# A change to a kernel

A Trainium2 kernel in Tile for eight cores. Each change is traced through the code before it is run; then its result is given, and at the end why.

## The inputs

From the reference program:

~~~python
D_MODEL = 1024
BATCH = 1
SEQ = 256
DEPTH = 1
N_HEADS_A = 8
HEAD_DIM_A = 64
WIDTH_A = N_HEADS_A * HEAD_DIM_A
KV_RANK = 256
N_HEADS_IDX = 8
HEAD_DIM_IDX = 64
TOPK_MAX = 256
Q_BLOCK = 128
N_BUCKETS = 32
MAX_DISTANCE = 128
N_HEADS_M = 4
HEAD_DIM_M = 128
WIDTH_M = N_HEADS_M * HEAD_DIM_M
CONV_WIDTH = 4
CHUNK = 64
N_GROUPS = 4
EXPERTS_PER_GROUP = 4
N_EXPERTS = N_GROUPS * EXPERTS_PER_GROUP
TOP_K_EXP = 2
D_EXPERT = 512
LN_EPS = 1e-5
ALPHA = (2.0 * DEPTH) ** 0.25
BETA = (8.0 * DEPTH) ** -0.25
IN_SPLITS = (
    WIDTH_A,
    KV_RANK,
    N_HEADS_IDX * HEAD_DIM_IDX,
    HEAD_DIM_IDX,
    N_HEADS_IDX,
    2 * WIDTH_M,
    WIDTH_M,
    N_HEADS_M,
    N_HEADS_M,
    WIDTH_M,
    D_MODEL,
    D_MODEL,
)
D_IN = sum(IN_SPLITS)
kernel_name = "hybrid_dsa_mlstm_hmoe_deepnorm"
_drawn_inputs = setup_float32
def setup_float32(seed: int = 0) -> dict:
    key = jax.random.key(0)
    ks = jax.random.split(key, 26)
    n = lambda k, shape, s: jax.random.normal(k, shape, jnp.float32) * s
    L = DEPTH
    return {
        "x": n(ks[0], (BATCH, SEQ, D_MODEL), 1.0),
        "w_in": n(ks[1], (L, D_MODEL, D_IN), D_MODEL ** -0.5),
        "conv_w": n(ks[2], (L, CONV_WIDTH, 2 * WIDTH_M), CONV_WIDTH ** -0.5),
        "conv_b": n(ks[3], (L, 2 * WIDTH_M), 0.02),
        "kv_norm_g": 1.0 + n(ks[4], (L, KV_RANK), 0.02),
        "w_uk": n(ks[5], (L, KV_RANK, N_HEADS_A, HEAD_DIM_A), KV_RANK ** -0.5),
        "w_uv": n(ks[6], (L, KV_RANK, N_HEADS_A, HEAD_DIM_A), KV_RANK ** -0.5),
        "rel_bias": n(ks[7], (N_BUCKETS, N_HEADS_A), 0.5),
        "b_i": n(ks[8], (L, N_HEADS_M), 0.1),
        "b_f": jnp.linspace(3.0, 6.0, N_HEADS_M, dtype=jnp.float32)[None, :] + n(ks[9], (L, N_HEADS_M), 0.1),
        "mh_norm_g": 1.0 + n(ks[10], (L, N_HEADS_M, HEAD_DIM_M), 0.02),
        "w_up_a": n(ks[11], (L, WIDTH_A, D_MODEL), WIDTH_A ** -0.5),
        "w_up_m": n(ks[12], (L, WIDTH_M, D_MODEL), WIDTH_M ** -0.5),
        "w_out": n(ks[13], (L, D_MODEL, D_MODEL), BETA * D_MODEL ** -0.5),
        "ln1_g": 1.0 + n(ks[14], (L, D_MODEL), 0.02),
        "ln1_b": n(ks[15], (L, D_MODEL), 0.02),
        "w_grp": n(ks[16], (L, D_MODEL, N_GROUPS), D_MODEL ** -0.5),
        "b_grp": n(ks[17], (L, N_GROUPS), 0.01),
        "w_rt": n(ks[18], (L, D_MODEL, N_EXPERTS), D_MODEL ** -0.5),
        "b_rt": n(ks[19], (L, N_EXPERTS), 0.01),
        "w_gate": n(ks[20], (L, N_EXPERTS, D_MODEL, D_EXPERT), D_MODEL ** -0.5),
        "w_up": n(ks[21], (L, N_EXPERTS, D_MODEL, D_EXPERT), D_MODEL ** -0.5),
        "w_down": n(ks[22], (L, N_EXPERTS, D_EXPERT, D_MODEL), BETA * D_EXPERT ** -0.5),
        "ln2_g": 1.0 + n(ks[23], (L, D_MODEL), 0.02),
        "ln2_b": n(ks[24], (L, D_MODEL), 0.02),
    }
def setup_float32(seed=0):
    import zlib
    import numpy as np
    out = dict(_drawn_inputs(seed))
    spreads = {}
    factors = {'conv_b': 6.664,
     'kv_norm_g': 8.0,
     'b_i': 64.0,
     'mh_norm_g': 31.042,
     'b_grp': 25.476,
     'b_rt': 31.262,
     'ln2_g': 8.467,
     'ln2_b': 8.276}
    for name, (base, spread) in spreads.items():
        noise = np.random.default_rng([zlib.crc32(name.encode()), seed]).standard_normal(out[name].shape)
        drawn = base * np.exp(spread * noise) if base else spread * noise
        out[name] = jnp.asarray(drawn.astype(out[name].dtype))
    for name, factor in factors.items():
        out[name] = (out[name] * factor).astype(out[name].dtype)
    return out
def setup_inputs():
    return {k: jnp.asarray(v).astype(jnp.bfloat16) for k, v in setup_float32(0).items()}
~~~

## The kernel

This version passes the check below. Parts that the changes do not touch are left out, as marked.

~~~python
import math
import numpy as np
import concourse.bass as bass
from concourse import mybir
BF = mybir.dt.bfloat16
F32 = mybir.dt.float32
AF = mybir.ActivationFunctionType
OP = mybir.AluOpType
AX = mybir.AxisListType
RG = [list(range(8))]
ALPHA = 2.0 ** 0.25
EPS = 1e-5
A_HI = 1.1875
A_LO = ALPHA - A_HI
NEG = -1e30
def input_shard_spec():
    eight = ("core_a", "core_b", "hbm")
    return {
        "w_gate": (None, eight, None, None),
        "w_up": (None, eight, None, None),
        "w_down": (None, eight, None, None),
        "w_up_a": (None, None, eight),
        "w_up_m": (None, None, eight),
        "w_out": (None, eight, None),
    }
def _buckets():
    d = np.arange(256)
    ratio = np.log(np.maximum(d, 1).astype(np.float32) / np.float32(16)) / np.float32(math.log(8))
    large = np.minimum(16 + (ratio * np.float32(16)).astype(np.int32), 31)
    return np.where(d < 16, d, large)
def kernel(tc, ins, outs):
    nc = tc.nc
    V, S, G, T, SY = nc.vector, nc.scalar, nc.gpsimd, nc.tensor, nc.sync
# ... lines 34 to 53 left out
    rtab = nc.dram_tensor("rtab", [8, 512], BF)
    from contextlib import ExitStack
    with ExitStack() as es:
        sb = es.enter_context(tc.sbuf_pool(name="sb", bufs=1))
        tmp = es.enter_context(tc.sbuf_pool(name="tmp", bufs=2))
        ps = es.enter_context(tc.psum_pool(name="ps", bufs=8))
        def P(shape, dt=F32, name="bank"):
            return ps.tile(shape, dt, name=name, tag="bank")
        SP = mybir.EngineType.SP
        ET = mybir.EngineType
        es.enter_context(tc.manual_schedule(engines={SP}))
        fr = ExitStack()
        fr.enter_context(tc.manual_schedule(engines={ET.PE, ET.DVE, ET.Activation, ET.Pool}))
        xin = sb.tile([128, 2, 1024], BF, name="xin")
        S.dma_start(out=xin[:, 1, :], in_=x[128:256, :])
        SY.dma_start(out=xin[:, 0, :], in_=x[0:128, :])
        wki = sb.tile([128, 8, 72], BF, name="wki")
        S.dma_start(out=wki[:], in_=w_in[:, :, 1280:1352])
        wqi = sb.tile([128, 8, 512], BF, name="wqi")
        SY.dma_start(out=wqi[:, 0:4], in_=w_in[:, 0:4, 768:1280])
        SY.dma_start(out=wqi[:, 4:8], in_=w_in[:, 4:8, 768:1280])
        wif = sb.tile([128, 8, 2, 4], BF, name="wif")
        S.dma_start(out=wif[:], in_=w_in[:, :, 2888:2896].rearrange("p k (g n) -> p k g n", g=2))
        cft = sb.tile([128, 160], F32, name="cft")
        SY.dma_start(out=cft[:], in_=cf[:, :])
        relb = sb.tile([32, 8], BF, name="relb")
        S.dma_start(out=relb[:], in_=ins["rel_bias"][:, :])
        cbt = sb.tile([128, 576], BF, name="cbt")
        oht = sb.tile([32, 256], BF, name="oht")
        G.dma_start(out=oht[:], in_=ohd[:, :])
        G.dma_start(out=cbt[:], in_=cb[:, :])
        cw, cbias = {}, {}
        bif = sb.tile([128, 2], BF, name="bif")
        for nm, base in (("q", 0), ("k", 512)):
            cw[nm] = sb.tile([128, 4], BF, name="cw" + nm)
            cbias[nm] = sb.tile([1, 128], BF, name="cbias" + nm)
        pid = SY.partition_id()
        head = SY.snap(pid // 2)
        cmt = sb.tile([32, 256], F32, name="cmt")
        SY.dma_start(out=cmt[:], in_=cmd[bass.ds(pid * 32, 32), :])
        wck = sb.tile([128, 8, 256], BF, name="wck")
        SY.dma_start(out=wck[:], in_=w_in[:, :, 512:768])
        SY.dma_start(out=bif[:, 0:1], in_=ins["b_i"][0:1, bass.ds(head, 1)].partition_broadcast(128))
        SY.dma_start(out=bif[:, 1:2], in_=ins["b_f"][0:1, bass.ds(head, 1)].partition_broadcast(128))
        wml = {nm: sb.tile([128, 8, 128], BF, name="wml" + nm) for nm in "qkvo"}
        mbase = dict(q=1352, k=1864, v=2376, o=2896)
        def ld_ml(nm):
            SY.dma_start(out=wml[nm][:], in_=w_in[:, :, bass.ds(head * 128 + mbase[nm], 128)])
        ld_ml("q")
        for nm, base in (("q", 0), ("k", 512)):
# ... lines 104 to 106 left out
        kg = sb.tile([128, 2], BF, name="kg")
        SY.dma_start(out=kg[:], in_=ins["kv_norm_g"][0].rearrange("(a p) -> p a", p=128))
        wuk = sb.tile([128, 2, 512], BF, name="wuk")
        SY.dma_start(out=wuk[:], in_=ins["w_uk"][0].rearrange("(a p) h d -> p a (h d)", p=128))
        wqa = sb.tile([128, 8, 512], BF, name="wqa")
        SY.dma_start(out=wqa[:], in_=w_in[:, :, 0:512])
        ld_ml("v")
        wuv = sb.tile([128, 2, 512], BF, name="wuv")
        SY.dma_start(out=wuv[:], in_=ins["w_uv"][0].rearrange("(a p) h d -> p a (h d)", p=128))
        wrm = sb.tile([128, 512], BF, name="wrm")
        V.memset(wrm[:], 0.0)
        onesf = sb.tile([128, 128], F32, name="onesf")
        V.memset(onesf[:], 1.0)
        pidV = V.partition_id()
        parV = V.snap(pidV % 2)
        idt = sb.tile([128, 128], BF, name="idt")
        G.memset(idt[:], 1.0)
        G.affine_select(out=idt[:], in_=idt[:], pattern=[[-1, 128]], compare_op=OP.is_equal, fill=0.0, base=0, channel_multiplier=1)
        idb = idt[:]
        dum = sb.tile([128, 2], F32, name="dum")
# ... lines 127 to 129 left out
        iota = sb.tile([128, 256], BF, name="iota")
        G.iota(iota[:], pattern=[[1, 256]], base=1, channel_multiplier=0, allow_small_or_imprecise_dtypes=True)
        mhalf = sb.tile([128, 2], F32, name="mhalf")
        G.memset(mhalf[:], -0.5)
        inve = sb.tile([128, 2], F32, name="inve")
        G.memset(inve[:], math.exp(-1.0))
        epsr = sb.tile([1, 2], F32, name="epsr")
        G.memset(epsr[:, 0:1], 0.0)
        G.memset(epsr[:, 1:2], EPS)
        one1 = sb.tile([1, 256], F32, name="one1")
        G.memset(one1[:], 1.0)
        oneb = sb.tile([1, 256], BF, name="oneb")
        G.memset(oneb[:], 1.0)
        vt = sb.tile([128, 2, 129], BF, name="vt")
        G.memset(vt[:, :, 128:129], 1.0)
        tab = sb.tile([8, 512], BF, name="tab")
        G.memset(tab[:, 256:512], NEG)
        trit = sb.tile([128, 128], F32, name="trit")
        G.affine_select(out=trit[:], in_=onesf[:], pattern=[[1, 128]], compare_op=OP.is_ge, fill=0.0, base=0, channel_multiplier=-1)
        idft = sb.tile([128, 128], F32, name="idft")
        G.tensor_copy(idft[:], idt[:])
        mskD = sb.tile([128, 128], BF, name="mskD")
        G.memset(mskD[:], 0.0)
        G.affine_select(out=mskD[:], in_=mskD[:], pattern=[[1, 128]], compare_op=OP.is_ge, fill=NEG, base=0, channel_multiplier=-1)
# ... lines 154 to 162 left out
        def warm(n):
            p = P([128, 512], name="warm")
            for i in range(n):
                T.matmul(p[:], lhsT=wrm[:, 0:128], rhs=wrm[:], start=True, stop=True)
        warm(5)
        xT = sb.tile([128, 8, 256], BF, name="xT")
        for a in range(2):
# ... lines 170 to 174 left out
        xTo = sb.tile([128, 8, 32], BF, name="xTo")
# ... lines 176 to 181 left out
        kh = sb.tile([128, 256], BF, name="kh")
        kl = sb.tile([128, 256], BF, name="kl")
        S.copy(out=kh[:], in_=pk[:])
        V.tensor_tensor(out=kl[:], in0=pk[:], in1=kh[:], op=OP.subtract)
# ... lines 186 to 189 left out
        wsel = sb.tile([128, 2], F32, name="wsel")
        S.copy(out=wsel[:], in_=pw[:])
# ... lines 192 to 195 left out
        qh = sb.tile([128, 4, 32], BF, name="qh")
        ql = sb.tile([128, 4, 32], BF, name="ql")
        V.tensor_copy(qh[:], pq[:])
        V.tensor_tensor(out=ql[:], in0=pq[:], in1=qh[:], op=OP.subtract)
        wifs = sb.tile([128, 8, 2], BF, name="wifs")
        G.tensor_copy(wifs[:], wif[:, :, :, bass.ds(hidG, 1)].rearrange("p k g o -> p k (g o)"))
        bifF = sb.tile([128, 2], F32, name="bifF")
# ... lines 203 to 209 left out
        ig = sb.tile([128, 2], F32, name="ig")
        fg = sb.tile([128, 2], F32, name="fg")
        fa = sb.tile([128, 2], F32, name="fa")
        lf = sb.tile([128, 2], F32, name="lf")
# ... lines 214 to 216 left out
        G.tensor_tensor(out=fa[:], in0=inve[:], in1=fa[:], op=OP.pow)
        G.tensor_scalar(out=lf[:], in0=fg[:], scalar1=0.0, scalar2=None, op0=OP.min)
        S.copy(out=tab[:, 0:256], in_=ptab[:])
        S.dma_start(out=rtab[:, :], in_=tab[:])
        biasr = sb.tile([128, 2, 256], BF, name="biasr")
# ... lines 222 to 225 left out
        mg = sb.tile([128, 1], BF, name="mg")
        SY.dma_start(out=mg[:], in_=ins["mh_norm_g"][0, bass.ds(head, 1), :].rearrange("o p -> p o"))
        ld_ml("o")
        wg_ = {}
        for nm, base in (("a", 3408), ("m", 4432)):
            wg_[nm] = sb.tile([128, 8, 128], BF, name="wgt" + nm)
            SY.dma_start(out=wg_[nm][:], in_=w_in[:, :, bass.ds(pid * 128 + base, 128)])
        wua = sb.tile([128, 4, 128], BF, name="wua")
        SY.dma_start(out=wua[:], in_=ins["w_up_a"][0].rearrange("(k p) n -> p k n", p=128))
        wum = sb.tile([128, 4, 128], BF, name="wum")
        SY.dma_start(out=wum[:], in_=ins["w_up_m"][0].rearrange("(k p) n -> p k n", p=128))
        wout = sb.tile([128, 1024], BF, name="wout")
        SY.dma_start(out=wout[:], in_=ins["w_out"][0])
        xo4 = sb.tile([128, 256], BF, name="xo4")
        xr = x[bass.ds(pid * 32, 32), :]
        SY.dma_start(out=xo4[:], in_=bass.AP(xr.tensor, xr.offset, [[256, 4], [1024, 32], [1, 256]], runtime_checks=xr.runtime_checks))
        lnp = {}
        wge = sb.tile([128, 2, 8, 512], BF, name="wge")
        wue = sb.tile([128, 2, 8, 512], BF, name="wue")
        wde = sb.tile([128, 2, 4, 1024], BF, name="wde")
        def ld_ln(nm):
            lnp[nm] = sb.tile([128, 256], BF, name=nm)
            row = ins[nm][0:1, :]
            SY.dma_start(out=lnp[nm][:], in_=bass.AP(row.tensor, row.offset, [[256, 4], [0, 32], [1, 256]]))
        w_src = {"g": ("w_gate", wge, 4), "u": ("w_up", wue, 4), "d": ("w_down", wde, 2)}
        def ld_half(nm, e, h, dep=None):
            src, dst, n = w_src[nm]
            k0 = n * h
            if dep is not None:
                G.tensor_copy(dst[0:1, e, k0, 0:1], dep)
            SY.dma_start(out=dst[:, e, k0:k0 + n], in_=ins[src][0, e, 128 * k0:128 * (k0 + n), :].rearrange("(k p) n -> p k n", p=128))
        ld_ln("ln1_g")
        ld_ln("ln1_b")
        wrt = sb.tile([128, 8, 20], BF, name="wrt")
        SY.dma_start(out=wrt[:, :, 0:4], in_=ins["w_grp"][0].rearrange("(k p) n -> p k n", p=128))
        SY.dma_start(out=wrt[:, :, 4:20], in_=ins["w_rt"][0].rearrange("(k p) n -> p k n", p=128))
        brt = sb.tile([1, 20], BF, name="brt")
        SY.dma_start(out=brt[:, 0:4], in_=ins["b_grp"][0:1, :])
        SY.dma_start(out=brt[:, 4:20], in_=ins["b_rt"][0:1, :])
        ld_half("g", 0, 0)
        rw = sb.tile([128, 2, 256], F32, name="rw")
# ... lines 267 to 277 left out
        sc = sb.tile([32, 256], F32, name="sc")
        V.tensor_tensor(out=sc[:], in0=pscore[:], in1=cmt[:], op=OP.add)
        S.activation(fa[:], fa[:], AF.Ln, bias=onesf[:, 0:1])
        G.tensor_tensor(out=lf[:], in0=fa[:], in1=lf[:], op=OP.subtract)
        S.activation(dum[:, 1:2], onesf[:, 0:1], AF.Exp)
        wk_ = sb.tile([32, 256], F32, name="wk_")
        m8 = sb.tile([32, 8], F32, name="m8")
        def topk_step(i):
            src = sc if i == 0 else wk_
            V.max(m8[:], src[:])
            V.match_replace(wk_[:], m8[:], src[:], -3e38)
        cn = sb.tile([128, 2, 256], BF, name="cn")
        ssq = sb.tile([128, 2], F32, name="ssq")
        rst = sb.tile([128, 2], F32, name="rst")
        junk = sb.tile([128, 256], BF, name="junk")
        pF = P([128, 2])
        pc = P([128, 2, 256])
        nF = sb.tile([128, 2], F32, name="nF")
        gc = sb.tile([128, 2], F32, name="gc")
        pgr = P([1, 256])
        grow = sb.tile([1, 256], F32, name="grow")
        nmrow = sb.tile([1, 256], BF, name="nmrow")
        dg, cbf, u, pvs, pus = {}, {}, {}, {}, {}
        def conv_tables(nm):
            dg[nm] = sb.tile([128, 4, 128], BF, name="dg" + nm)
            G.tensor_tensor(out=dg[nm][:], in0=idb.unsqueeze(1).to_broadcast([128, 4, 128]),
                            in1=cw[nm][:].unsqueeze(2).to_broadcast([128, 4, 128]), op=OP.mult)
        def pc_half(a):
            for k in range(8):
                T.matmul(pc[:, a, :], lhsT=xT[:, k, 128 * a:128 * a + 128], rhs=wck[:, k, :], start=k == 0, stop=k == 7)
        def project(nm):
            pus[nm] = P([128, 256])
            for k in range(8):
                T.matmul(pus[nm][:], lhsT=wml[nm][:, k, :], rhs=xT[:, k, :], start=k == 0, stop=k == 7)
# ... lines 312 to 315 left out
        S.copy(out=nF[:], in_=pF[:])
        G.tensor_tensor(out=gc[:], in0=ig[:], in1=nF[:], op=OP.add)
# ... lines 318 to 323 left out
        S.mul(out=grow[:], in_=pgr[:], mul=-1.0)
        G.tensor_scalar(out=rst[:], in0=ssq[:], scalar1=1.0 / 256, scalar2=EPS, op0=OP.mult, op1=OP.add)
        G.tensor_tensor(out=rst[:], in0=rst[:], in1=mhalf[:], op=OP.pow)
        for i in range(4):
            topk_step(i)
        V.tensor_tensor_scan(out=nmrow[:], data0=one1[:], data1=grow[:], initial=0.0, op0=OP.mult, op1=OP.min)
        kgf = sb.tile([128, 2], F32, name="kgf")
        G.tensor_copy(kgf[:], kg[:])
        mgf = sb.tile([128, 1], F32, name="mgf")
        negr = sb.tile([32, 128], BF, name="negr")
        G.tensor_scalar(out=negr[:], in0=repb, scalar1=NEG, scalar2=None, op0=OP.mult)
        project("q")
        u["q"] = sb.tile([128, 256], BF, name="uq")
        S.copy(out=u["q"][:], in_=pus["q"][:])
# ... lines 338 to 340 left out
        u["k"] = sb.tile([128, 256], BF, name="uk")
        S.copy(out=u["k"][:], in_=pus["k"][:])
        pct = P([128, 2, 256], BF)
        def conv(nm):
            pvs[nm] = P([128, 256])
            T.matmul(pvs[nm][:], lhsT=cbias[nm][:], rhs=oneb[:], start=True, stop=False)
            for j in (3, 2, 1, 0):
                sh = 3 - j
                T.matmul(pvs[nm][:, sh:256], lhsT=dg[nm][:, j, :], rhs=u[nm][:, 0:256 - sh], start=False, stop=j == 0)
# ... lines 350 to 354 left out
        cT = sb.tile([128, 2, 256], BF, name="cT")
        for r in range(2):
            S.activation(cT[:, r, :], pct[:, r, :], AF.Copy, scale=kgf[:, r:r + 1])
        qk, th = {}, {}
        for nm in "qk":
            th[nm] = sb.tile([128, 256], F32, name="th" + nm)
            qk[nm] = sb.tile([128, 256], BF, name="qk" + nm)
            S.activation(th[nm][:], pvs[nm][:], AF.Tanh, scale=0.5)
        KT = sb.tile([128, 4, 256], BF, name="KT")
# ... lines 364 to 370 left out
        qa = sb.tile([128, 4, 32], BF, name="qa")
# ... lines 372 to 375 left out
        S.mul(out=qa[:], in_=pqa[:], mul=0.125)
# ... lines 377 to 385 left out
        msk = sb.tile([32, 256], BF, name="msk")
        V.tensor_tensor(out=msk[:], in0=wk_[:], in1=sc[:], op=OP.is_equal)
        for nm in "qk":
            V.scalar_tensor_tensor(out=qk[nm][:], in0=th[nm][:], scalar=1.0, in1=pvs[nm][:], op0=OP.add, op1=OP.mult)
        PT = sb.tile([128, 2, 2, 128], BF, name="PT")
        snda = sb.tile([128, 128], BF, name="snda")
        sndh = sb.tile([128, 128], BF, name="sndh")
        pls, mxs, pes, dens, pns = [], [], [], [], []
        for g in range(2):
# ... lines 395 to 401 left out
            mxs.append(sb.tile([128, 1], F32, name=f"mx{g}"))
            pes.append(sb.tile([128, 256], BF, name=f"pe{g}"))
            dens.append(sb.tile([128, 1], F32, name=f"den{g}"))
            pns.append(sb.tile([128, 256], BF, name=f"pn{g}"))
# ... lines 406 to 408 left out
        Dm = sb.tile([128, 384], F32, name="Dm")
        S.activation(Dm[:, 0:256], pD[:, 0:256], AF.Exp, bias=gc[:, 0:1])
        S.activation(Dm[:, 256:384], pD[:, 256:384], AF.Exp, bias=gc[:, 1:2])
        flo = sb.tile([128, 2], F32, name="flo")
# ... lines 413 to 417 left out
        G.tensor_tensor(out=flo[:], in0=flo[:], in1=flo[:], op=OP.mult)
        G.tensor_scalar(out=mgf[:], in0=mg[:], scalar1=0.5, scalar2=None, op0=OP.mult)
        VV = sb.tile([128, 2, 512], BF, name="VV")
# ... lines 421 to 430 left out
        S.copy(out=vt[:, :, 0:128], in_=pv_[:])
        SD = sb.tile([128, 384], BF, name="SD")
# ... lines 433 to 455 left out
        rca = sb.tile([128, 8, 128], BF, name="rca")
        rch = sb.tile([128, 8, 128], BF, name="rch")
        def gather(src, dst, body=None):
            with tc.collective(replica_groups=RG, shared_outs=[dst[:]], sems=1) as cc:
                (sem,) = cc.sems
                if body is not None:
                    body()
                inc = cc.remote_dma_broadcast_einops(dst[:], src[:], remote_sem=sem, repeat="R p f -> S p R f")
                cc.wait_inc(sem, inc, acquire=[dst[:]])
        gather(snda, rca)
        st = sb.tile([128, 8], F32, name="st")
        S.copy(out=st[:, 2:4], in_=pN[:, :, 128])
        for a in range(2):
            S.activation(junk[:, 0:128], pN[:, a, 0:128], AF.Square, scale=128 ** -0.5, accum_out=st[:, a:a + 1])
        V.tensor_tensor(out=st[:, 2:4], in0=st[:, 2:4], in1=st[:, 2:4], op=OP.mult)
        V.tensor_tensor(out=st[:, 2:4], in0=st[:, 2:4], in1=flo[:], op=OP.max)
        V.scalar_tensor_tensor(out=st[:, 4:6], in0=st[:, 2:4], scalar=EPS, in1=st[:, 0:2], op0=OP.mult, op1=OP.add)
        G.tensor_tensor(out=st[:, 6:8], in0=st[:, 4:6], in1=mhalf[:], op=OP.pow)
        sg = {}
        def gate_proj(nm):
            p = P([128, 2, 8, 16])
            for k in range(8):
                T.matmul(p[:].rearrange("p a s u -> p s a u"), lhsT=wg_[nm][:, k, :], rhs=xT[:, k, :].rearrange("p (s a u) -> p s a u", s=8, a=2),
                         start=k == 0, stop=k == 7)
            sg[nm] = sb.tile([128, 2, 8, 16], F32, name="sg" + nm)
            return p
        def readout():
# ... lines 483 to 485 left out
            so = sb.tile([128, 256], F32, name="so")
            S.activation(so[:], p[:], AF.Tanh, scale=0.5)
            hn = sb.tile([128, 2, 128], BF, name="hn")
# ... lines 489 to 495 left out
            hT = sb.tile([128, 256], F32, name="hT")
# ... lines 497 to 500 left out
        ld_half("g", 0, 1, dep=rch[0:1, 7, 0:1])
# ... lines 502 to 508 left out
        ya = sb.tile([128, 2, 8, 16], BF, name="ya")
        ym = sb.tile([128, 2, 8, 16], BF, name="ym")
        V.scalar_tensor_tensor(out=ya[:], in0=sg["a"][:], scalar=1.0, in1=pa[:], op0=OP.add, op1=OP.mult)
        mo = sb.tile([128, 2, 1024], BF, name="mo")
# ... lines 513 to 521 left out
        V.scalar_tensor_tensor(out=ym[:], in0=sg["m"][:], scalar=1.0, in1=pmm[:], op0=OP.add, op1=OP.mult)
        for a in range(2):
            for c2 in range(2):
# ... lines 525 to 528 left out
                else:
                    V.tensor_scalar(out=S_out, in0=pmo[a, c2][:], scalar1=0.5, scalar2=None, op0=OP.mult)
        def exchange_rows(src, res, name):
            pr_ = P([128, 256])
            for i, (d, r) in enumerate(res):
                T.matmul(pr_[:], lhsT=d[:], rhs=r[:], start=i == 0, stop=False, skip_group_check=True)
            dst = sb.tile([128, 2, 1024], BF, name=name)
            with tc.collective(replica_groups=RG, shared_outs=[dst[:]], sems=1) as cc:
                (sem,) = cc.sems
                inc = cc.remote_dma_broadcast_einops(dst[:], src[:], remote_sem=sem, rearrange="R (S u) a f -> S (R u) a f")
                cc.wait_inc(sem, inc, acquire=[dst[:]])
            for a in range(2):
                for q in range(4):
                    T.matmul(pr_[32 * q:32 * q + 32, :], lhsT=redb[:, a, :], rhs=dst[:, a, 256 * q:256 * q + 256], start=False, stop=a == 1, skip_group_check=True)
            return pr_, dst
        ahi = sb.tile([128, 128], BF, name="ahi")
        alo = sb.tile([128, 128], BF, name="alo")
        G.tensor_scalar(out=ahi[:], in0=idb, scalar1=A_HI, scalar2=None, op0=OP.mult)
        G.tensor_scalar(out=alo[:], in0=idb, scalar1=A_LO, scalar2=None, op0=OP.mult)
        pmix, pmix_in = exchange_rows(mo, ((ahi, xo4), (alo, xo4)), "min_")
        def layer_norm(z, g, b, name):
            zs = sb.tile([128, 256], F32, name=name + "z")
            s2 = sb.tile([128, 2], F32, name=name + "s2")
            pst = P([128, 2])
            T.matmul(pst[:], lhsT=onesf[0:1, :], rhs=epsr[:], start=True, stop=False)
            V.tensor_scalar(out=zs[:], in0=z[:], scalar1=1.0, scalar2=0.0, op0=OP.mult, op1=OP.add, accum_out=s2[:, 0:1])
            S.activation(junk[:], z[:], AF.Square, accum_out=s2[:, 1:2])
            T.matmul(pst[:], lhsT=grpf, rhs=s2[:], start=False, stop=True)
            mv = sb.tile([128, 4], F32, name=name + "mv")
            V.tensor_copy(mv[:, 0:2], pst[:])
            V.scalar_tensor_tensor(out=mv[:, 2:3], in0=mv[:, 0:1], scalar=mv[:, 0:1], in1=mv[:, 1:2], op0=OP.mult, op1=OP.subtract, reverse1=True)
            G.tensor_tensor(out=mv[:, 3:4], in0=mv[:, 2:3], in1=mhalf[:, 0:1], op=OP.pow)
            xn = sb.tile([128, 256], F32, name=name + "xn")
            V.scalar_tensor_tensor(out=xn[:], in0=zs[:], scalar=mv[:, 0:1], in1=g[:], op0=OP.subtract, op1=OP.mult)
            o = sb.tile([128, 256], BF, name=name + "o")
            V.scalar_tensor_tensor(out=o[:], in0=xn[:], scalar=mv[:, 3:4], in1=b[:], op0=OP.mult, op1=OP.add)
            return o, xn, mv
# ... lines 566 to 569 left out
        xall = sb.tile([128, 8, 256], BF, name="xall")
# ... lines 571 to 574 left out
        x1To = sb.tile([128, 2, 128], BF, name="x1To")
# ... lines 576 to 583 left out
        rl = sb.tile([128, 20], F32, name="rl")
        V.tensor_copy(rl[:], pr[:])
        rs = sb.tile([128, 8], F32, name="rs")
        V.tensor_reduce(out=rs[:, 1:2], in_=rl[:, 0:4], axis=AX.X, op=OP.max, negate=True)
        ge = sb.tile([128, 4], F32, name="ge")
        S.activation(ge[:], rl[:, 0:4], AF.Exp, bias=rs[:, 1:2], accum_out=rs[:, 2:3])
        gm = sb.tile([128, 4], F32, name="gm")
        V.tensor_scalar(out=gm[:], in0=rl[:, 0:4], scalar1=rs[:, 1:2], scalar2=0.0, op0=OP.add, op1=OP.is_lt)
        el = sb.tile([128, 4, 4], F32, name="el")
        V.scalar_tensor_tensor(out=el[:], in0=gm[:].unsqueeze(2).to_broadcast([128, 4, 4]), scalar=NEG,
                               in1=rl[:, 4:20].rearrange("p (a b) -> p a b", a=4), op0=OP.mult, op1=OP.add)
        t8 = sb.tile([128, 8], F32, name="t8")
# ... lines 596 to 603 left out
        c0 = sb.tile([128, 16], F32, name="c0")
        c1 = sb.tile([128, 16], F32, name="c1")
        V.tensor_scalar(out=c0[:], in0=elf, scalar1=t8[:, 0:1], scalar2=rs[:, 5:6], op0=OP.is_equal, op1=OP.mult)
        V.tensor_scalar(out=c1[:], in0=elf, scalar1=t8[:, 1:2], scalar2=rs[:, 6:7], op0=OP.is_equal, op1=OP.mult)
        comb = sb.tile([128, 16], BF, name="comb")
        V.tensor_tensor(out=comb[:], in0=c0[:], in1=c1[:], op=OP.add)
        call = sb.tile([128, 8, 16], BF, name="call")
        gather(comb, call)
        x1f = sb.tile([128, 256], F32, name="x1f")
        V.scalar_tensor_tensor(out=x1f[:], in0=xn1[:], scalar=mv1[:, 3:4], in1=lnp["ln1_b"][:], op0=OP.mult, op1=OP.add)
        x1l = sb.tile([128, 256], BF, name="x1l")
# ... lines 615 to 620 left out
        cown = call[:, :, bass.ds(pidV * 2, 2)]
        mk = sb.tile([128, 8, 2], BF, name="mk")
        V.tensor_scalar(out=mk[:], in0=cown, scalar1=0.0, scalar2=None, op0=OP.is_gt)
        ppos = P([128, 9, 2])
        T.matmul(ppos[:, 0:8, :], lhsT=tribb, rhs=mk[:], start=True, stop=False, skip_group_check=True)
        for s_ in range(1, 9):
            T.matmul(ppos[:, s_:9, :], lhsT=sameb, rhs=mk[:, 0:9 - s_, :], start=False, stop=s_ == 8, skip_group_check=True)
        posm = sb.tile([128, 8, 2], F32, name="posm")
        V.tensor_tensor(out=posm[:], in0=ppos[:, 0:8, :], in1=mk[:], op=OP.mult)
        cnt = sb.tile([1, 4], mybir.dt.int32, name="cnt")
        V.tensor_scalar(out=cnt[:, 0:2], in0=ppos[0:1, 8, :], scalar1=1.0, scalar2=128.0, op0=OP.max, op1=OP.min)
        shr = []
        for e in range(2):
            n_e = T.value_load(cnt[0:1, e:e + 1], min_val=1, max_val=128)
            T.move_shape([T.shape_register(e)], [[(1, n_e)]])
            shr.append(T.shape_register(e))
        sel = sb.tile([128, 2, 8, 128], BF, name="sel")
        cwn = sb.tile([128, 8, 2], BF, name="cwn")
        xg = sb.tile([128, 2, 8, 128], BF, name="xg")
        selT = sb.tile([128, 2, 2, 8, 16], BF, name="selT")
        wsl = sb.tile([128, 2], F32, name="wsl")
        hd = sb.tile([128, 2, 4, 128], BF, name="hd")
        ys = sb.tile([128, 2, 1024], BF, name="ys")
        yo = sb.tile([128, 2, 1024], BF, name="yo")
        def select(e, base, engs):
            for r in range(8):
                engs[r].tensor_scalar(out=sel[:, e, r, :], in0=iota[:, base:base + 128], scalar1=posm[:, r, e:e + 1], scalar2=None, op0=OP.is_equal)
        def dispatch(e):
            pgx = [P([128, 2, 128]) for q in range(4)]
            for r in range(8):
                for d in range(2):
                    for q in range(4):
                        T.matmul(pgx[q][:, d, :], lhsT=xall[32 * q:32 * q + 32, r, 128 * d:128 * d + 128], rhs=sel[32 * q:32 * q + 32, e, r, :],
                                 start=r == 0 and d == 0, stop=r == 7, skip_group_check=True)
            for q in range(4):
                (S.copy if q % 2 else V.tensor_copy)(out=xg[:, e, 2 * q:2 * q + 2, :], in_=pgx[q][:])
        def slots():
            pst_ = P([128, 2, 8, 32], BF)
            pws = P([128, 2])
            for e in range(2):
                for r in range(8):
                    T.transpose(pst_[:, e, r], sel[0:32, e, r, :], idb[0:32, 0:32])
                    T.matmul(pws[:, e:e + 1], lhsT=sel[0:32, e, r, :], rhs=cwn[0:32, r, e:e + 1], start=r == 0, stop=r == 7)
            for e in range(2):
                S.copy(out=selT[:, e].rearrange("p a r u -> p r a u"), in_=pst_[:, e].rearrange("p r (a u) -> p r a u", a=2))
            V.tensor_copy(wsl[:], pws[:])
        def clear():
            p = P([128, 4, 128])
            T.matmul(p[:].rearrange("p f t -> p (f t)"), lhsT=wrm[:, 0:128], rhs=wrm[:], start=True, stop=False, skip_group_check=True)
            return p
        def project_e(p, w, e):
            for f in range(4):
                for k in range(8):
                    T.matmul(p[:, f, :].shape_from_register(shr[e]), lhsT=w[:, e, k, 128 * f:128 * f + 128], rhs=xg[:, e, k, :].shape_from_register(shr[e]),
                             start=False, stop=k == 7, skip_group_check=True)
        def swiglu(e, pg, pu):
            th = tmp.tile([128, 512], F32, name="thm")
            S.activation(th[:], pg[:].rearrange("p f t -> p (f t)"), AF.Tanh, scale=0.5)
            t1 = tmp.tile([128, 512], F32, name="t1m")
            V.scalar_tensor_tensor(out=t1[:], in0=th[:], scalar=1.0, in1=pg[:].rearrange("p f t -> p (f t)"), op0=OP.add, op1=OP.mult)
            V.scalar_tensor_tensor(out=hd[:, e].rearrange("p f t -> p (f t)"), in0=t1[:], scalar=0.5, in1=pu[:].rearrange("p f t -> p (f t)"), op0=OP.mult, op1=OP.mult)
        def down(e):
            for c2 in range(2):
                p = P([128, 512])
                for f in range(4):
                    T.matmul(p[:], lhsT=hd[:, e, f, :], rhs=wde[:, e, f, 512 * c2:512 * c2 + 512], start=f == 0, stop=f == 3)
                if c2:
                    S.activation(ys[:, e, 512:1024], p[:], AF.Copy, scale=wsl[:, e:e + 1])
                else:
                    V.tensor_scalar(out=ys[:, e, 0:512], in0=p[:], scalar1=wsl[:, e:e + 1], scalar2=None, op0=OP.mult)
        def scatter(put):
            for c2 in range(2):
                for a in range(2):
                    p = P([128, 512])
                    for e in range(2):
                        T.matmul(p[:], lhsT=selT[:, e, a].rearrange("p r u -> p (r u)"), rhs=ys[:, e, 512 * c2:512 * c2 + 512], start=e == 0, stop=e == 1)
                    put(a, c2, p)
        def put_first(a, c2, p):
            (S.copy if a else V.tensor_copy)(out=yo[:, a, 512 * c2:512 * c2 + 512], in_=p[:])
        select(0, 0, [V] * 8)
        dispatch(0)
        V.tensor_copy(cwn[:], cown)
        select(1, 0, [G, V] * 4)
        pg0 = clear()
        pu0 = clear()
        project_e(pg0, wge, 0)
        dispatch(1)
        project_e(pu0, wue, 0)
        swiglu(0, pg0, pu0)
        pg1 = clear()
        pu1 = clear()
        project_e(pg1, wge, 1)
        slots()
        project_e(pu1, wue, 1)
        swiglu(1, pg1, pu1)
        down(0)
        down(1)
        scatter(put_first)
        pf, _ = exchange_rows(yo, ((ahi, x1b), (alo, x1b), (ahi, x1l)), "yin")
        fin, _, _ = layer_norm(pf, lnp["ln2_g"], lnp["ln2_b"], "l2")
        fall = sb.tile([128, 8, 256], BF, name="fall")
# ... lines 722 to 726 left out
~~~

## The check

Each version is built for the chip and then run in the instruction-level simulator with its race detector on. The run must end, and the outputs must be finite and agree with the reference within bounds. A version can fail by a data race, a semaphore race, a deadlock, NaN or inf, wrong values, a read of memory that it has not written, or a refusal by the build. The simulator fills memory that was never written with NaN and refuses most reads of bytes that still belong to an earlier tile. Tile gives a tile its slot at its first write; tiles of one tag take their slots in the order in which the code first writes them, while other ready work may be reordered; a deadlock over slots is found when the kernel is built.

## Change 1, to the kernel above

~~~diff
--- before.py
+++ after.py
@@ -16,9 +16,6 @@
 def input_shard_spec():
     eight = ("core_a", "core_b", "hbm")
     return {
-        "w_gate": (None, eight, None, None),
-        "w_up": (None, eight, None, None),
-        "w_down": (None, eight, None, None),
         "w_up_a": (None, None, eight),
         "w_up_m": (None, None, eight),
         "w_out": (None, eight, None),
@@ -127,8 +124,12 @@
         S.activation(dum[:, 0:1], onesf[:, 0:1], AF.Ln)
         pidG = G.partition_id()
         hidG = G.snap(pidG // 2)
-        iota = sb.tile([128, 256], BF, name="iota")
-        G.iota(iota[:], pattern=[[1, 256]], base=1, channel_multiplier=0, allow_small_or_imprecise_dtypes=True)
+        iota = sb.tile([128, 128], BF, name="iota")
+        G.iota(iota[:], pattern=[[1, 128]], base=1, channel_multiplier=0, allow_small_or_imprecise_dtypes=True)
+        iotr = sb.tile([128, 128], BF, name="iotr")
+        G.iota(iotr[:], pattern=[[-1, 128]], base=128, channel_multiplier=0, allow_small_or_imprecise_dtypes=True)
+        pidx = sb.tile([128, 1], F32, name="pidx")
+        G.iota(pidx[:], pattern=[[0, 1]], base=1, channel_multiplier=1, allow_small_or_imprecise_dtypes=True)
         mhalf = sb.tile([128, 2], F32, name="mhalf")
         G.memset(mhalf[:], -0.5)
         inve = sb.tile([128, 2], F32, name="inve")
@@ -253,7 +254,7 @@
             k0 = n * h
             if dep is not None:
                 G.tensor_copy(dst[0:1, e, k0, 0:1], dep)
-            SY.dma_start(out=dst[:, e, k0:k0 + n], in_=ins[src][0, e, 128 * k0:128 * (k0 + n), :].rearrange("(k p) n -> p k n", p=128))
+            SY.dma_start(out=dst[:, e, k0:k0 + n], in_=ins[src][0, bass.ds(pid + 8 * e, 1), 128 * k0:128 * (k0 + n), :].rearrange("o (k p) n -> p (o k) n", p=128))
         ld_ln("ln1_g")
         ld_ln("ln1_b")
         wrt = sb.tile([128, 8, 20], BF, name="wrt")
@@ -498,6 +499,7 @@
             V.tensor_scalar(out=sndh[:], in0=hT[:, bass.ds(parV * 128, 128)], scalar1=mgf[:], scalar2=None, op0=OP.mult)
         gather(sndh, rch, readout)
         fr.close()
+        es.enter_context(tc.manual_schedule(engines={ET.PE, ET.DVE, ET.Activation}))
         ld_half("g", 0, 1, dep=rch[0:1, 7, 0:1])
         ld_half("u", 0, 0)
         pgm = gate_proj("m")
@@ -528,10 +530,12 @@
                     S.mul(out=S_out, in_=pmo[a, c2][:], mul=0.5)
                 else:
                     V.tensor_scalar(out=S_out, in0=pmo[a, c2][:], scalar1=0.5, scalar2=None, op0=OP.mult)
-        def exchange_rows(src, res, name):
+        def residual(res):
             pr_ = P([128, 256])
             for i, (d, r) in enumerate(res):
                 T.matmul(pr_[:], lhsT=d[:], rhs=r[:], start=i == 0, stop=False, skip_group_check=True)
+            return pr_
+        def exchange_rows(src, pr_, name):
             dst = sb.tile([128, 2, 1024], BF, name=name)
             with tc.collective(replica_groups=RG, shared_outs=[dst[:]], sems=1) as cc:
                 (sem,) = cc.sems
@@ -545,7 +549,7 @@
         alo = sb.tile([128, 128], BF, name="alo")
         G.tensor_scalar(out=ahi[:], in0=idb, scalar1=A_HI, scalar2=None, op0=OP.mult)
         G.tensor_scalar(out=alo[:], in0=idb, scalar1=A_LO, scalar2=None, op0=OP.mult)
-        pmix, pmix_in = exchange_rows(mo, ((ahi, xo4), (alo, xo4)), "min_")
+        pmix, pmix_in = exchange_rows(mo, residual(((ahi, xo4), (alo, xo4))), "min_")
         def layer_norm(z, g, b, name):
             zs = sb.tile([128, 256], F32, name=name + "z")
             s2 = sb.tile([128, 2], F32, name=name + "s2")
@@ -608,6 +612,7 @@
         comb = sb.tile([128, 16], BF, name="comb")
         V.tensor_tensor(out=comb[:], in0=c0[:], in1=c1[:], op=OP.add)
         call = sb.tile([128, 8, 16], BF, name="call")
+        ppos = P([128, 9, 2])
         gather(comb, call)
         x1f = sb.tile([128, 256], F32, name="x1f")
         V.scalar_tensor_tensor(out=x1f[:], in0=xn1[:], scalar=mv1[:, 3:4], in1=lnp["ln1_b"][:], op0=OP.mult, op1=OP.add)
@@ -618,105 +623,147 @@
             ld_half(nm, e, h)
         ld_ln("ln2_g")
         ld_ln("ln2_b")
-        cown = call[:, :, bass.ds(pidV * 2, 2)]
+        pgx = [P([128, 2, 128]) for q in range(4)]
+        pgs = [P([128, 4, 128]) for e in range(2)]
+        pup = P([128, 4, 128])
+        for p in (*pgx, *pgs, pup):
+            n_ = 256 if p in pgx else 512
+            T.matmul(p[:].rearrange("p f t -> p (f t)"), lhsT=wrm[:, 0:128], rhs=wrm[:, 0:n_], start=True, stop=False, skip_group_check=True)
+        cown = call[:].rearrange("p r (e c) -> p r e c", e=2)[:, :, :, bass.ds(pidV, 1)].rearrange("p r e o -> p r (e o)")
         mk = sb.tile([128, 8, 2], BF, name="mk")
         V.tensor_scalar(out=mk[:], in0=cown, scalar1=0.0, scalar2=None, op0=OP.is_gt)
-        ppos = P([128, 9, 2])
         T.matmul(ppos[:, 0:8, :], lhsT=tribb, rhs=mk[:], start=True, stop=False, skip_group_check=True)
         for s_ in range(1, 9):
             T.matmul(ppos[:, s_:9, :], lhsT=sameb, rhs=mk[:, 0:9 - s_, :], start=False, stop=s_ == 8, skip_group_check=True)
+        cnt = sb.tile([1, 4], mybir.dt.int32, name="cnt")
+        V.tensor_scalar(out=cnt[:, 0:2], in0=ppos[0:1, 8, :], scalar1=1.0, scalar2=128.0, op0=OP.max, op1=OP.min)
         posm = sb.tile([128, 8, 2], F32, name="posm")
         V.tensor_tensor(out=posm[:], in0=ppos[:, 0:8, :], in1=mk[:], op=OP.mult)
-        cnt = sb.tile([1, 4], mybir.dt.int32, name="cnt")
-        V.tensor_scalar(out=cnt[:, 0:2], in0=ppos[0:1, 8, :], scalar1=1.0, scalar2=128.0, op0=OP.max, op1=OP.min)
-        shr = []
-        for e in range(2):
-            n_e = T.value_load(cnt[0:1, e:e + 1], min_val=1, max_val=128)
-            T.move_shape([T.shape_register(e)], [[(1, n_e)]])
-            shr.append(T.shape_register(e))
         sel = sb.tile([128, 2, 8, 128], BF, name="sel")
+        xg = sb.tile([128, 2, 8, 128], BF, name="xg")
+        dgw = sb.tile([32, 8, 2, 32], BF, name="dgw")
         cwn = sb.tile([128, 8, 2], BF, name="cwn")
-        xg = sb.tile([128, 2, 8, 128], BF, name="xg")
-        selT = sb.tile([128, 2, 2, 8, 16], BF, name="selT")
-        wsl = sb.tile([128, 2], F32, name="wsl")
+        selT = sb.tile([128, 2, 8, 16], BF, name="selT")
         hd = sb.tile([128, 2, 4, 128], BF, name="hd")
-        ys = sb.tile([128, 2, 1024], BF, name="ys")
+        ys = sb.tile([128, 1024], BF, name="ys")
         yo = sb.tile([128, 2, 1024], BF, name="yo")
-        def select(e, base, engs):
-            for r in range(8):
-                engs[r].tensor_scalar(out=sel[:, e, r, :], in0=iota[:, base:base + 128], scalar1=posm[:, r, e:e + 1], scalar2=None, op0=OP.is_equal)
+        why = "clamped where it is computed"
+        sgn = (1, -1)
+        def width(eng, e):
+            n_e = eng.value_load(cnt[0:1, e:e + 1], min_val=1, max_val=128)
+            eng.move_shape([eng.shape_register(e)], [[(sgn[e], n_e)]])
+        def own(ap, e):
+            return (ap[:, ::-1] if e else ap).shape_from_register(T.shape_register(e))
         def dispatch(e):
-            pgx = [P([128, 2, 128]) for q in range(4)]
             for r in range(8):
                 for d in range(2):
                     for q in range(4):
                         T.matmul(pgx[q][:, d, :], lhsT=xall[32 * q:32 * q + 32, r, 128 * d:128 * d + 128], rhs=sel[32 * q:32 * q + 32, e, r, :],
-                                 start=r == 0 and d == 0, stop=r == 7, skip_group_check=True)
+                                 start=False, stop=r == 7, skip_group_check=True)
             for q in range(4):
                 (S.copy if q % 2 else V.tensor_copy)(out=xg[:, e, 2 * q:2 * q + 2, :], in_=pgx[q][:])
-        def slots():
-            pst_ = P([128, 2, 8, 32], BF)
-            pws = P([128, 2])
-            for e in range(2):
-                for r in range(8):
-                    T.transpose(pst_[:, e, r], sel[0:32, e, r, :], idb[0:32, 0:32])
-                    T.matmul(pws[:, e:e + 1], lhsT=sel[0:32, e, r, :], rhs=cwn[0:32, r, e:e + 1], start=r == 0, stop=r == 7)
-            for e in range(2):
-                S.copy(out=selT[:, e].rearrange("p a r u -> p r a u"), in_=pst_[:, e].rearrange("p r (a u) -> p r a u", a=2))
-            V.tensor_copy(wsl[:], pws[:])
-        def clear():
-            p = P([128, 4, 128])
-            T.matmul(p[:].rearrange("p f t -> p (f t)"), lhsT=wrm[:, 0:128], rhs=wrm[:], start=True, stop=False, skip_group_check=True)
-            return p
         def project_e(p, w, e):
             for f in range(4):
                 for k in range(8):
-                    T.matmul(p[:, f, :].shape_from_register(shr[e]), lhsT=w[:, e, k, 128 * f:128 * f + 128], rhs=xg[:, e, k, :].shape_from_register(shr[e]),
+                    T.matmul(own(p[:, f, :], e), lhsT=w[:, e, k, 128 * f:128 * f + 128], rhs=own(xg[:, e, k, :], e),
                              start=False, stop=k == 7, skip_group_check=True)
-        def swiglu(e, pg, pu):
+        def swiglu(pg, pu, out, dt=F32):
             th = tmp.tile([128, 512], F32, name="thm")
-            S.activation(th[:], pg[:].rearrange("p f t -> p (f t)"), AF.Tanh, scale=0.5)
+            S.activation(th[:], pg, AF.Tanh, scale=0.5)
             t1 = tmp.tile([128, 512], F32, name="t1m")
-            V.scalar_tensor_tensor(out=t1[:], in0=th[:], scalar=1.0, in1=pg[:].rearrange("p f t -> p (f t)"), op0=OP.add, op1=OP.mult)
-            V.scalar_tensor_tensor(out=hd[:, e].rearrange("p f t -> p (f t)"), in0=t1[:], scalar=0.5, in1=pu[:].rearrange("p f t -> p (f t)"), op0=OP.mult, op1=OP.mult)
-        def down(e):
-            for c2 in range(2):
-                p = P([128, 512])
-                for f in range(4):
-                    T.matmul(p[:], lhsT=hd[:, e, f, :], rhs=wde[:, e, f, 512 * c2:512 * c2 + 512], start=f == 0, stop=f == 3)
-                if c2:
-                    S.activation(ys[:, e, 512:1024], p[:], AF.Copy, scale=wsl[:, e:e + 1])
-                else:
-                    V.tensor_scalar(out=ys[:, e, 0:512], in0=p[:], scalar1=wsl[:, e:e + 1], scalar2=None, op0=OP.mult)
-        def scatter(put):
+            V.scalar_tensor_tensor(out=t1[:], in0=th[:], scalar=1.0, in1=pg, op0=OP.add, op1=OP.mult)
+            V.scalar_tensor_tensor(out=out, in0=t1[:], scalar=0.5, in1=pu, op0=OP.mult, op1=OP.mult)
+        def slots(p):
+            for r in range(8):
+                for e in range(2):
+                    T.matmul(p[:, r, :], lhsT=sel[0:32, e, r, :], rhs=dgw[:, r, e, :], start=e == 0, stop=e == 1)
+            S.copy(out=selT[:].rearrange("p a r u -> p r a u"), in_=p[:].rearrange("p r (a u) -> p r a u", a=2))
+        def down(pd):
+            for e in range(2):
+                for c2 in range(2):
+                    for f in range(4):
+                        T.matmul(pd[c2][:], lhsT=hd[:, e, f, :], rhs=wde[:, e, f, 512 * c2:512 * c2 + 512], start=e + f == 0, stop=e + f == 4)
+            V.tensor_copy(ys[:, 0:512], pd[0][:])
+            S.copy(out=ys[:, 512:1024], in_=pd[1][:])
+        def scatter(p4, put):
             for c2 in range(2):
                 for a in range(2):
-                    p = P([128, 512])
-                    for e in range(2):
-                        T.matmul(p[:], lhsT=selT[:, e, a].rearrange("p r u -> p (r u)"), rhs=ys[:, e, 512 * c2:512 * c2 + 512], start=e == 0, stop=e == 1)
-                    put(a, c2, p)
+                    T.matmul(p4[c2, a][:], lhsT=selT[:, a].rearrange("p r u -> p (r u)"), rhs=ys[:, 512 * c2:512 * c2 + 512], start=True, stop=True)
+                    put(a, c2, p4[c2, a])
         def put_first(a, c2, p):
             (S.copy if a else V.tensor_copy)(out=yo[:, a, 512 * c2:512 * c2 + 512], in_=p[:])
-        select(0, 0, [V] * 8)
+        def put_more(a, c2, p):
+            V.scalar_tensor_tensor(out=yo[:, a, 512 * c2:512 * c2 + 512], in0=yo[:, a, 512 * c2:512 * c2 + 512], scalar=past[:, 1:2], in1=p[:], op0=OP.mult, op1=OP.add)
+        flat = "p f t -> p (f t)"
+        for r in range(8):
+            V.tensor_scalar(out=sel[:, 0, r, :], in0=iota[:, 0:128], scalar1=posm[:, r, 0:1], scalar2=None, op0=OP.is_equal)
+        width(T, 0)
         dispatch(0)
+        cntf = sb.tile([128, 2], F32, name="cntf")
+        V.tensor_copy(cntf[:], ppos[:, 8, :])
+        over = sb.tile([1, 4], mybir.dt.int32, name="over")
+        past = sb.tile([128, 2], F32, name="past")
+        G.memset(past[:], 0.0)
+        G.tensor_tensor(out=over[:, 0:1], in0=cntf[0:1, 0:1], in1=cntf[0:1, 1:2], op=OP.add)
+        for r in range(8):
+            (V if r % 2 else G).tensor_scalar(out=sel[:, 1, r, :], in0=iotr[:], scalar1=posm[:, r, 1:2], scalar2=None, op0=OP.is_equal)
         V.tensor_copy(cwn[:], cown)
-        select(1, 0, [G, V] * 4)
-        pg0 = clear()
-        pu0 = clear()
-        project_e(pg0, wge, 0)
+        G.tensor_tensor(out=dgw[:].rearrange("p r e u -> p (r e) u"), in0=idb[0:32, 0:32].unsqueeze(1).to_broadcast([32, 16, 32]),
+                        in1=cwn[0:32].rearrange("p r e -> p (r e)").unsqueeze(2).to_broadcast([32, 16, 32]), op=OP.mult)
+        project_e(pgs[0], wge, 0)
+        width(T, 1)
         dispatch(1)
-        project_e(pu0, wue, 0)
-        swiglu(0, pg0, pu0)
-        pg1 = clear()
-        pu1 = clear()
-        project_e(pg1, wge, 1)
-        slots()
-        project_e(pu1, wue, 1)
-        swiglu(1, pg1, pu1)
-        down(0)
-        down(1)
-        scatter(put_first)
-        pf, _ = exchange_rows(yo, ((ahi, x1b), (alo, x1b), (ahi, x1l)), "yin")
+        project_e(pup, wue, 0)
+        swiglu(pgs[0][:].rearrange(flat), pup[:].rearrange(flat), hd[:, 0].rearrange(flat))
+        project_e(pgs[1], wge, 1)
+        slots(P([128, 8, 32]))
+        project_e(pup, wue, 1)
+        swiglu(pgs[1][:].rearrange(flat), pup[:].rearrange(flat), hd[:, 1].rearrange(flat))
+        down([P([128, 512]) for c2 in range(2)])
+        scatter({(c2, a): P([128, 512]) for c2 in range(2) for a in range(2)}, put_first)
+        def batch(bk, bt):
+            posg = tmp.tile([128, 8, 2], F32, name="posg")
+            V.tensor_copy(posg[:, :, 0], posm[:, :, 0])
+            V.scalar_tensor_tensor(out=posg[:, :, 1], in0=posm[:, :, 1], scalar=cntf[:, 0:1], in1=mk[:, :, 1], op0=OP.add, op1=OP.mult)
+            V.tensor_scalar(out=posg[:], in0=posg[:], scalar1=past[:, 0:1], scalar2=None, op0=OP.subtract)
+            for e in range(2):
+                for r in range(8):
+                    V.tensor_scalar(out=sel[:, e, r, :], in0=iota[:, 0:128], scalar1=posg[:, r, e:e + 1], scalar2=None, op0=OP.is_equal)
+            both = xg[:, 1]
+            V.tensor_tensor(out=both, in0=sel[:, 0], in1=sel[:, 1], op=OP.add)
+            own_ = tmp.tile([128, 2], F32, name="own_")
+            V.tensor_scalar(out=own_[:, 0:1], in0=pidx[:], scalar1=past[:, 0:1], scalar2=cntf[:, 0:1], op0=OP.add, op1=OP.is_le)
+            V.tensor_scalar(out=own_[:, 1:2], in0=own_[:, 0:1], scalar1=-1.0, scalar2=1.0, op0=OP.mult, op1=OP.add)
+            for q in range(4):
+                for r in range(8):
+                    T.matmul(bk[q][:, 0:256], lhsT=both[32 * q:32 * q + 32, r, :], rhs=xall[32 * q:32 * q + 32, r, :], start=r == 0, stop=r == 7)
+                (S.copy if q % 2 else V.tensor_copy)(out=ys[:, 256 * q:256 * q + 256], in_=bk[q][:, 0:256])
+            for k in range(8):
+                T.transpose(bt[:, k, :], ys[:, 128 * k:128 * k + 128], idb)
+            V.tensor_copy(xg[:, 0], bt[:])
+            for e in range(2):
+                for p, w in ((bk[2 * e], wge), (bk[2 * e + 1], wue)):
+                    for k in range(8):
+                        T.matmul(p[:], lhsT=xg[:, 0, k, :], rhs=w[:, e, k, :], start=k == 0, stop=k == 7)
+                hs = tmp.tile([128, 512], F32, name="hsm")
+                swiglu(bk[2 * e][:], bk[2 * e + 1][:], hs[:])
+                V.tensor_scalar(out=ys[:, 512 * e:512 * e + 512], in0=hs[:], scalar1=own_[:, e:e + 1], scalar2=None, op0=OP.mult)
+            for k in range(8):
+                T.transpose(bt[:, k, :], ys[:, 128 * k:128 * k + 128], idb)
+            V.tensor_copy(hd[:].rearrange("p e f t -> p (e f) t"), bt[:])
+            slots(bk[4][:, 0:256].rearrange("p (r t) -> p r t", r=8))
+            down(bk[0:2])
+            scatter({(c2, a): bk[2 * (1 - c2) + a] for c2 in range(2) for a in range(2)}, put_more)
+            V.tensor_scalar(out=past[:, 0:1], in0=past[:, 0:1], scalar1=128.0, scalar2=None, op0=OP.add)
+            V.memset(past[:, 1:2], 1.0)
+        pf_res = residual(((ahi, x1b), (alo, x1b), (ahi, x1l)))
+        rv = nc.values_load(over[0:1, 0:1], min_val=0, max_val=256, skip_runtime_bounds_check_because=why)
+        bk = [P([128, 512]) for i in range(5)]
+        bt = P([128, 8, 128], BF)
+        with tc.If(rv > 128):
+            with tc.For_i(0, 2, 1):
+                batch(bk, bt)
+        pf, _ = exchange_rows(yo, pf_res, "yin")
         fin, _, _ = layer_norm(pf, lnp["ln2_g"], lnp["ln2_b"], "l2")
         fall = sb.tile([128, 8, 256], BF, name="fall")
         gather(fin, fall)
~~~

### Trace

1. The hunks in order.
 a. `input_shard_spec`: the three expert weights lose their sharding.
 b. `iota` shrinks to [128,128]; `iotr` (128 down to 1) and `pidx` (1 to 128, F32) are new.
 c. `ld_half` indexes expert `pid + 8 * e` in DRAM.
 d. After `fr.close()`, PE, DVE and Activation are put in manual order.
 e. `exchange_rows` is split: `residual` makes the bank, the rest takes it.
 f. `ppos` is named earlier. `pgx` (4), `pgs` (2) and `pup` are made and cleared early, tag "bank".
 g. `cown` picks columns pid and pid+8 of `call`.
 h. Expert 1 fills slots from the back with a negative shape register; `ys` and `selT` are shared by both experts.
 i. `over`, `past`, `cntf` and `batch` under `tc.If(rv > 128)` with `For_i(0, 2, 1)` form an overflow path.

2. Do weights, counts and combine weights name the same expert? Weights: `bass.ds(pid + 8 * e, 1)`, so core 3 holds experts 3 and 11, and at most 7+8=15 is addressed in a dimension of 16. `cown` rearranges 16 as `(e c)` with e=2, c=8 and takes `bass.ds(pidV, 1)`: column 3 and column 8+3=11. Without the spec entry, `ins["w_gate"]` has all 16 experts, like the other inputs that have no entry. The pattern `"o (k p) n -> p (o k) n"` has o=1, the same kind of size-1 merge as `"p k g o -> p k (g o)"` on `wif`, where strides also do not chain. DRAM reads on the SP queue, ordinary shapes. The mapping agrees.

3. Slot numbering. `iota` column j holds j+1, so expert 0's position p goes to column p-1. `iotr` is base 128, step -1: column j holds 128-j, so position 1 goes to column 127 and position n1 to column 128-n1. All integers to 128 are exact in BF16. Positions above 128 match nothing. `own` for e=1 takes `ap[:, ::-1]`, starting at column 127, with register entry `(-1, n_e)`: columns 127 to 128-n1. That is the same set as `sel[:, 1]`. Is a negative step legal in the register? The entry is a [step, count] pair as in an access pattern, and the start is placed at the high end to match. Nothing printed forbids it, but the Trainium skill does not say how a shape register treats a sign. A residual risk remains.

4. PSUM content of `pgx`. The clear writes 256 columns with `start=True`, all zeros since `wrm` is memset to 0.0, so the written bits are set and the data is 0. `dispatch(0)` uses `start=False` over d=0 and d=1: adds to 0. `dispatch(1)` also uses `start=False` and adds on top of expert 0's columns. Is that wrong? `xg[:, 1]` then holds expert 0's tokens in columns 0..n0-1 and expert 1's in 128-n1..127. `project_e(pgs[1], wge, 1)` reads only expert 1's columns. With n0=30, n1=40, columns 0–29 and 88–127 are disjoint. Overlap occurs only with n0+n1 > 128, which is what `over` tests. Between the two dispatches the copies to `xg[:, 0]` must read first: a write after read on the same tile, ordered by Tile. Each q has its own bank, so the four row tiles never meet in one bank, which the PSUM page of the Trainium skill requires.

5. `pup` is shared by both experts. `project_e(pup, wue, 0)` adds to zeros in columns 0..n0-1 of each f. `swiglu` reads it into `hd[:, 0]`. Outside expert 0's columns `pgs[0]` is 0, so (tanh 0 + 1)*0 = 0. Then expert 1 adds to columns 128-n1..127, still zero. The stale expert 0 columns of `pup` meet `pgs[1]`=0 and give 0. All of `pgs` and `pup` was cleared over 512 columns, so no unwritten read. With a zero count the clamp gives width 1: for n0=0, column 0 of `xg[:, 0]` is zero. For n1=0 column 127 would only matter if n0 were 128. This is closed for ordinary loads.

6. Gather back. `slots`: for r, e=0 has `start=True`, e=1 accumulates; out[slot,u] = sel[u,slot]*c. The next r's start clears bits of the bank, not data, and the previous r is finished. `dgw` as `(r e)` matches `cwn` [.,8,2]. `down`: first matmul per bank is e+f=0; e=1,f=0 has sum 1 and does not restart; stop at 4 is e=1,f=3. Two banks, one group each. `ys` is the sum over experts of disjoint rows; `selT` carries the weight that `wsl` carried before. `scatter` is then a single matmul. Values agree with the former two-expert sum.

7. Bank slots, 8. First writes in code order: `pgx` 4, `pgs` 2, `pup` 1, then `ppos`: 8 together. Could an older bank still be held? `pr` is copied to `rl` earlier, `pmix` is read by the first layer norm before `comb`. Lines 615 to 620 are left out, but `ld_half` ends there and x1b/x1l are SBUF. Next, `slots(P([128, 8, 32]))` is the ninth: `ppos` is last read by the `cntf` copy, and `pgx` by the `dispatch(1)` copies, both earlier in every engine's order. Two `pd` and four scatter banks come after; five slots (`pgx`, `ppos`) plus `pgs`, `pup` free progressively, each reader written before the next writer. `pf_res` plus five `bk` plus `bt` make 7. No cycle appears.

8. Manual order on PE, DVE and Activation. It is enough that every wait points to an earlier instruction in the code. `width(T, 0)` waits on `cnt`, written before; `dispatch(1)` waits on `sel[:, 1]` from DVE and Pool, both earlier. Pool's `dgw` needs `cwn`, copied before on DVE, and `slots` comes later on PE. Gate banks: gate pair, `pa`, `pmm` and four `pmo` make 8 at most, and the tag order of their first writes was already code order; lines 502 to 508 and 513 to 521 are left out and are not guessed at.

9. Engine legality. `put_more`, `swiglu` and `cntf` each take at most one PSUM tensor. Pool touches `cntf`, `idb`, `cwn`, `iotr`, `posm`, all SBUF. `over` is written as int32 from F32 counts, like `cnt`. A BF16 transpose fills `bt`, 8*128*2 = 2048 bytes, one bank, with even aligned runs.

10. Overflow path. A token picks one group, and pid and pid+8 lie in different groups, so the sum is at most 256: the limits of `values_load` and two trips of 128 fit. First trip: past=0, and `past[:, 1:2]`=0 replaces `yo` by p; second: past=128 and scalar 1.0 adds. `posg` for expert 1 is offset by n0 and masked by `mk`. `own_` tests pidx+past <= n0. `bk[2]`, `bk[3]` for c2=0 and `bk[0]`, `bk[1]` for c2=1 are rewritten after `down` was copied to `ys`. Does `bk`, first written inside the block, break the builder? All accesses lie inside the loop, and slots remain. With a mean of 32 per expert the sum is near 64, so the branch is probably skipped.

11. The held `pf_res` bank: written with start then no stop, untouched by the If, continued by `exchange_rows` with `start=False`. It is its own tile, so no other start clears its bits.

12. Space: +1 KiB `dgw`, +4 KiB `hsm`, -2 KiB `ys`, -0.5 KiB `selT`, small others; growth is small.

13. Weighing: no data fault, unwritten read or slot cycle was found. The riskiest new access is the second accumulation into `pgx` and `pup` without a clear, closed by `own(...)` together with `rv > 128`. What remains is build risk in the negative shape register and the loop inside the If. The forecast is that the version passes.

Verdict before the run: it passes the check (chance of passing: 73 in 100).

### Result

The version was refused by the build.

~~~text
AssertionError: tensor_tensor on nc.gpsimd: an integer add needs in0, in1 and out of one dtype, got dt.float32, dt.float32 and dt.int32 (neuron-cc: NCC_EBIR028 "Integer TensorTensor operation add requires matching dtypes for all operands"); convert first, or use nc.vector.tensor_tensor
~~~

## Trying a fix

The message refuses a `tensor_tensor` add on `nc.gpsimd` whose inputs are float32 and whose output is int32. In the change that is the line `G.tensor_tensor(out=over[:, 0:1], in0=cntf[0:1, 0:1], in1=cntf[0:1, 1:2], op=OP.add)`: `cntf` is F32 and `over` is int32. Step 9 likened it to `cnt`, but `cnt` is written by `V.tensor_scalar`, on the Vector engine. The new overflow count set the fault off. A repair can form the sum where float32 inputs may be converted on output, and keep `over` int32 for `values_load`. The message itself offers `nc.vector.tensor_tensor`. `V` wrote `cntf` just before, so the same line on `V` needs no extra tile or cast. No other printed Pool add has an integer operand.

~~~diff
--- before.py
+++ after.py
@@ -705,5 +705,5 @@
         past = sb.tile([128, 2], F32, name="past")
         G.memset(past[:], 0.0)
-        G.tensor_tensor(out=over[:, 0:1], in0=cntf[0:1, 0:1], in1=cntf[0:1, 1:2], op=OP.add)
+        V.tensor_tensor(out=over[:, 0:1], in0=cntf[0:1, 0:1], in1=cntf[0:1, 1:2], op=OP.add)
         for r in range(8):
             (V if r % 2 else G).tensor_scalar(out=sel[:, 1, r, :], in0=iotr[:], scalar1=posm[:, r, 1:2], scalar2=None, op0=OP.is_equal)
~~~

The add now runs on the Vector engine, after the copy that fills `cntf` and ahead of every reader of `over`. Its sum is at most 256, exact in float32. Both inputs start in partition 0, and no space is added. The refusal may have hidden a second fault in code not built yet: the entry `(-1, n_e)` of the shape register, or the banks `bk` and `bt` first written in the loop inside `tc.If`. A pass is somewhat likelier than not. Chance of passing: 60 in 100.

The patched version passed the check.

The pass confirms that the build takes the add on the Vector engine, and the negative shape register and the loop inside `tc.If` with it. It does not show whether the overflow branch ran, and the patched version was not run on a chip. The patch cures the fault. It gives up only the placement of one small sum on Pool, and no other printed line needs the same mend.

## Why change 1 failed

The deciding rule is the builder's: an integer add issued from Pool needs one dtype for both inputs and the output, and the int32 output is what makes the builder count the add as an integer one. The GPSIMD page of the Trainium skill gives the background: the exact integer add there covers operands all of one 32-bit integer dtype. Before the change no printed Pool add had an integer output.

On a chip. The build refuses this version, so no program exists and nothing reaches a chip.

The trace in hindsight. Step 9 failed. It wrote "`over` is written as int32 from F32 counts, like `cnt`" and left the point there. Engine, instruction and operation all differ: `cnt` is written by `V.tensor_scalar` with `max` and `min`, so the likeness proved nothing. For Pool the step checked only which memory it touches, although the line printed `G.` and `op=OP.add`, and the declarations showed F32 and int32.

Step 13 put the remaining build risk in the negative shape register and in the loop inside the `If`. The patched version keeps both and passed, so neither was a ground for refusal. Step 7's order of first writes holds: `ppos` is created before `pgx`, `pgs` and `pup` but first written after their clears. Step 12's `ys` saving of 2 KiB holds too.

Step 13 also calls the second accumulation closed by `own(...)` together with `rv > 128`. That leaves out the case that step 5 touches: with n0=128 and n1=0 the sum is 128, so the branch is skipped, while the clamp gives expert 1 a width of 1. Its column 127 of `xg[:, 1]` then holds a token of expert 0, and the product wrongly enters `ys`. This played no part in the refusal, and nothing printed shows that the check's inputs reach that case.

To carry over. When a change adds a `tensor_tensor` add on `nc.gpsimd` with an int32 output, write down the dtypes of both inputs and of the output, since the builder demands one dtype for all three. A neighbouring write to the same dtype by another engine and another operation does not show that it is allowed.
